# A change to a kernel

A Trainium2 kernel in raw Bass. Each change is traced through the code before it is run; then its result is given, and at the end why.

## The inputs

From the reference program:

~~~python
D_MODEL = 2048
BATCH = 1
SEQ = 512
DEPTH = 1
GRID_W = 64
NA_HEADS = 16
NA_HEAD_DIM = 64
NA_WIDTH = NA_HEADS * NA_HEAD_DIM
NA_WIN_ROWS = 8
NA_WIN_COLS = 16
NA_QBLOCK_COLS = 16
NA_KBLOCK_COLS = NA_QBLOCK_COLS + NA_WIN_COLS
ML_HEADS = 4
ML_HEAD_DIM = 256
ML_WIDTH = ML_HEADS * ML_HEAD_DIM
ML_CHUNK = 128
CONV_WIDTH = 3
D_FF = 5504
LN_EPS = 1e-5
NEG_BIG = -1e30
DEEPNORM_ALPHA = (2 * DEPTH) ** 0.25
DEEPNORM_BETA = (8 * DEPTH) ** -0.25
IN_SIZES = (3 * NA_WIDTH, ML_WIDTH, ML_WIDTH, ML_WIDTH, ML_WIDTH, 4 * ML_HEADS, 2 * D_MODEL)
IN_WIDTH = sum(IN_SIZES)
IN_SPLIT_POINTS = tuple(int(v) for v in np.cumsum(IN_SIZES)[:-1])
kernel_name = "hybrid_natten_mlstm_convglu_deepnorm"
_drawn_inputs = setup_inputs
def setup_inputs(seed: int = 0) -> dict:
    key = jax.random.key(seed)
    ks = jax.random.split(key, 20)
    f32 = jnp.float32
    nrm = lambda k, shape, sc: jax.random.normal(k, shape, f32) * sc
    L = DEPTH
    return {
        "x": nrm(ks[0], (BATCH, SEQ, D_MODEL), 1.0),
        "w_in": nrm(ks[1], (L, D_MODEL, IN_WIDTH), D_MODEL ** -0.5),
        "na_rpb": nrm(ks[2], (L, NA_HEADS, 2 * NA_WIN_ROWS - 1, 2 * NA_WIN_COLS - 1), 0.1),
        "ml_conv_w": nrm(ks[3], (L, CONV_WIDTH, 2 * ML_WIDTH), CONV_WIDTH ** -0.5),
        "ml_conv_b": nrm(ks[4], (L, 2 * ML_WIDTH), 0.02),
        "ml_igate_b": nrm(ks[5], (L, 2 * ML_HEADS), 0.1),
        "ml_fgate_b": jnp.linspace(3.0, 6.0, 2 * ML_HEADS, dtype=f32)[None, :] + nrm(ks[6], (L, 2 * ML_HEADS), 0.1),
        "ml_norm_w": 1.0 + nrm(ks[7], (L, ML_WIDTH), 0.1),
        "w_branch_na": nrm(ks[8], (L, NA_WIDTH, D_MODEL), NA_WIDTH ** -0.5),
        "w_branch_ml": nrm(ks[9], (L, ML_WIDTH, D_MODEL), ML_WIDTH ** -0.5),
        "w_out": nrm(ks[10], (L, D_MODEL, D_MODEL), D_MODEL ** -0.5 * DEEPNORM_BETA),
        "ln1_g": 1.0 + nrm(ks[11], (L, D_MODEL), 0.1),
        "ln1_b": nrm(ks[12], (L, D_MODEL), 0.02),
        "ffn_w_up": nrm(ks[13], (L, D_MODEL, 2 * D_FF), D_MODEL ** -0.5),
        "ffn_conv_w": nrm(ks[14], (L, CONV_WIDTH, D_FF), CONV_WIDTH ** -0.5),
        "ffn_conv_b": nrm(ks[15], (L, D_FF), 0.02),
        "ffn_w_down": nrm(ks[16], (L, D_FF, D_MODEL), D_FF ** -0.5 * DEEPNORM_BETA),
        "ln2_g": 1.0 + nrm(ks[17], (L, D_MODEL), 0.1),
        "ln2_b": nrm(ks[18], (L, D_MODEL), 0.02),
    }
def setup_inputs(seed=0):
    import zlib
    import numpy as np
    out = dict(_drawn_inputs(seed))
    spreads = {}
    factors = {'na_rpb': 8.0,
     'ml_conv_b': 8.0,
     'ml_igate_b': 46.005,
     'ml_norm_w': 3.755,
     'ln1_b': 2.775,
     'ffn_conv_b': 8.0,
     'ln2_b': 2.856}
    for name, (base, spread) in spreads.items():
        noise = np.random.default_rng([zlib.crc32(name.encode()), seed]).standard_normal(out[name].shape)
        drawn = base * np.exp(spread * noise) if base else spread * noise
        out[name] = __import__('jax').numpy.asarray(drawn.astype(out[name].dtype))
    for name, factor in factors.items():
        out[name] = (out[name] * factor).astype(out[name].dtype)
    return out
~~~

## The kernel

This version passes the check below. Parts that the changes do not touch are left out, as marked.

~~~python
import math
import numpy as np
import concourse.bass as bass
from concourse import mybir
from contextlib import ExitStack
F32 = mybir.dt.float32
F32R = mybir.dt.float32r
ACT = mybir.ActivationFunctionType
ALU = mybir.AluOpType
AX = mybir.AxisListType
P = 128
S = 512
D = 2048
KB = D // P
TT = S // P
GRID_W = 64
ROWS = S // GRID_W
# ... lines 18 to 20 left out
STRIP = 8
# ... lines 22 to 26 left out
ML_H = 4
DFF = 5504
FB = DFF // P
G = 8
NG = FB // G
TAIL = FB - NG * G
RPB_R, RPB_C = 15, 31
RPB_HEAD = RPB_R * RPB_C
TABLE = 7 * RPB_C + KCOLS + WIN_COLS
PAD = 16
NEG = -1e30
# ... lines 38 to 43 stand in the diff
U_NA = U_ML + ML_H * 32
U_MG = U_NA + 4 * 24
U_WO = U_MG + 16 * 12
U_FF = U_WO + 4 * KB
U_TL = U_FF + NG * (8 * G + 4 * G)
U_END = U_TL + TAIL * 8 + 4 * TAIL
# ... lines 50 to 52 left out
def build(nc, x, w_in, na_rpb, ml_conv_w, ml_conv_b, ml_igate_b, ml_fgate_b, ml_norm_w, w_bna, w_bml,
          w_out, ln1_g, ln1_b, w_up, ffn_conv_w, ffn_conv_b, w_down, ln2_g, ln2_b, consts, out):
    ctx = ExitStack()
    with ctx:
# ... lines 57 to 63 left out
        whi = sb("whi", [P, HL, 512], 16 * K, F32R)
        wlo = sb("wlo", [P, HL, 512], 24 * K, F32R)
# ... lines 66 to 109 left out
        res = sb("res", [P, TT, D], 96 * K)
        ht_hi = sb("ht_hi", [P, KB, S], 128 * K, F32R)
        ht_lo = sb("ht_lo", [P, KB, S], 160 * K, F32R)
        ac_hi = sb("ac_hi", [P, G, S], 32 * K, F32R)
        ac_lo = sb("ac_lo", [P, G, S], 48 * K, F32R)
        g1b = sb("g1b", [P, D], 64 * K)
        b1b = sb("b1b", [P, D], 72 * K)
        g2b = sb("g2b", [P, D], 80 * K)
        b2b = sb("b2b", [P, D], 88 * K)
# ... lines 119 to 124 left out
        st = sb("st", [P, TT, 4, 6], 204 * K + 640)
        mv = sb("mv", [P, TT, 2], 204 * K + 1024)
        rstd = sb("rstd", [P, TT], 204 * K + 1056)
        nmu = sb("nmu", [P, TT], 204 * K + 1088)
# ... lines 129 to 133 left out
        veps = sb("veps", [P, TT], 204 * K + 1312)
        rpb_pad = nc.dram_tensor("rpb_pad", [PAD + NA_H * RPB_HEAD + PAD], F32)
        rdram = nc.dram_tensor("rdram", [ML_H, 2 * S], F32)
        def blk_of(tile, n):
            return tile[:, :, :].rearrange("p k s -> p (k s)")[:, bass.ds(n * S, S)]
# ... lines 139 to 145 left out
            return ap.rearrange("p (b r e) -> p b r e", r=ROWS, e=STRIP)
        ps = ctx.enter_context(nc.psum_tensor("ps", [P, 8, 512], F32))
        x_in = [sem(f"x_in{n}") for n in range(4)]
        weights_in = [sem(f"weights_in{i}") for i in range(RAW)]
        w_hi_ready, w_lo_ready, unit_used = sem("w_hi_ready"), sem("w_lo_ready"), sem("unit_used")
        names = """act_done cols_done cols_ps const_in conv_a conv_b conv_sg d_free dve_mark e_done em_row exp_fx
# ... lines 152 to 158 stand in the diff
            xt_hi_done xt_lo_done xt_ps y_mul yhi_done ylo_done yna_h yna_l yps_done ypv_done""".split()
        s = {n: sem(n) for n in names}
        STARTS_AT_ONE = """w_done qk_done ylo_done vtr_done y_mul pv_done na_vt_ps mix_done qkt_done pv_free
            free_v free_o na_qk_done yna_l merge_sg wo_free d_free""".split()
        def split_hooks(split):
            return {u: [lambda kb=kb: split(kb) for kb in range(KB - 1) if min(19 + kb // 3, 23) == u] for u in range(19, 24)}
# ... lines 165 to 176 left out
        def _(sp):
            def unit(src, shape, u, n, **dims):
                sp.wait_ge(w_lo_ready, u + n + 1)
                sp.sem_inc(s["sp_mark"], 1)
# ... lines 181 to 183 left out
                sp.dma_start(dst, src).then_inc(weights_in[n % RAW], 16)
# ... lines 185 to 215 left out
            with sp.Fori(0, NG) as g:
                with sp.Fori(0, 2) as i:
                    for c in range(4):
                        for k in range(8):
                            unit(wup[:, 4 * (k % 4):4 * (k % 4) + 4, bass.ds(g * (G * P) + i * 512 + (c * P + DFF * (k // 4)), P)],
                                 "p (k c) -> p k c", U_FF + g * 96 + i * 32, 8 * c + k, k=4)
                with sp.Fori(0, 2) as i:
                    for half in range(2):
                        for k in range(G):
                            unit(w_down[0][bass.ds(g * (G * P) + k * P, P), bass.ds(i * 1024 + half * 512, 512)],
                                 None, U_FF + g * 96 + 64 + i * 16, 8 * half + k)
            for c in range(TAIL):
                for k in range(8):
                    j = NG * G + c
                    first = j * P + DFF * (k // 4)
                    unit(wup[:, 4 * (k % 4):4 * (k % 4) + 4, first:first + P], "p (k c) -> p k c", U_TL, 8 * c + k, k=4)
            for n in range(4):
# ... lines 233 to 248 stand in the diff
            pool.sem_inc(unit_used, HL)
            for n in STARTS_AT_ONE + ["wo_free", "d_free"]:
                pool.sem_inc(s[n], 1)
            pool.sem_inc(s["u_mul"], 4)
            pool.sem_inc(s["act_done"], 2)
            pool.dma_start(tri[:, :, :], consts[:, P:3 * P].rearrange("p (d c) -> p d c", d=2)).then_inc(s["const_in"], 16)
            pool.dma_start(wg[:, :, :], win[:, C_GATE:C_GATE + 16].rearrange("(k p) c -> p k c", p=P)).then_inc(s["wg_in"], 16)
            loads = [(0, PAR_MLW, ml_conv_w[0].rearrange("w (b p) -> w b p", p=P), 3, 16),
                     (0, PAR_MLB, ml_conv_b[0].rearrange("(b p) -> b p", p=P), 0, 16),
                     (0, PAR_NW, ml_norm_w[0].rearrange("(b p) -> b p", p=P), 0, 8),
                     (0, PAR_G1, ln1_g[0].rearrange("(b p) -> b p", p=P), 0, 16),
                     (0, PAR_B1, ln1_b[0].rearrange("(b p) -> b p", p=P), 0, 16),
# ... lines 261 to 263 left out
            for tile, r0, src, w, nb in loads:
                for i in range(max(w, 1)):
                    pool.dma_start(prow[r0 + i * nb:r0 + (i + 1) * nb, tile, :], src[i] if w else src).then_inc(s["par_in"], 16)
# ... lines 267 to 271 left out
            pool.memset(zpad[:, :], 0.0).then_inc(s["pad_zero"], 1)
            pool.wait_ge(s["pad_zero"], 1)
            rp = rpb_pad.ap()
            end = PAD + NA_H * RPB_HEAD
            pool.dma_start(rp[0:PAD].rearrange("(o n) -> o n", o=1), zpad[:, :]).then_inc(s["pad_out"], 16)
            pool.dma_start(rp[end:end + PAD].rearrange("(o n) -> o n", o=1), zpad[:, :]).then_inc(s["pad_out"], 16)
            pool.dma_start(rp[PAD:end].rearrange("(h n) -> h n", h=NA_H),
                           na_rpb[0].rearrange("h r c -> h (r c)")).then_inc(s["pad_out"], 16)
            def load_table(i):
                for b in range(2):
                    for qr in range(ROWS):
                        p0 = (b * ROWS + qr) * STRIP
                        first = PAD + 4 * i * RPB_HEAD + (7 - qr) * RPB_C - STRIP * b - STRIP
                        pool.dma_start(table[p0:p0 + STRIP, :, 0:TABLE],
                                       bass.AP(rpb_pad, first, [[1, STRIP], [RPB_HEAD, 4], [1, TABLE]])).then_inc(s["table_in"], 16)
            pool.memset(ones4[:, :], 1.0).then_inc(s["ones_set"], 1)
            pool.memset(row_a[:, :, :, :], 0.0).then_inc(s["ones_set"], 1)
# ... lines 289 to 291 left out
            pool.wait_ge(s["pad_out"], 48)
# ... lines 293 to 296 left out
            pool.wait_ge(s["cols_done"], 1)
            pool.dma_start(namask[:, :, :], consts[:, 3 * P:3 * P + NJ * 256].rearrange("p (j c) -> p j c", j=NJ)).then_inc(s["mask_in"], 16)
            with pool.Fori(0, ML_H) as h:
                pool.wait_ge(s["w_done"], h * 4 + 1)
                src = bass.AP(rdram, h * (2 * S), [[0, P], [1, 2 * S]])
                pool.dma_start(rbc[:, :, :].rearrange("p d s -> p (d s)"), src).then_inc(s["r_in"], 16)
# ... lines 303 to 314 stand in the diff
            pool.wait_ge(s["ht_ps"], KB)
# ... lines 316 to 326 stand in the diff
                if isinstance(ub, int) and ub + k >= U_END:
                    return
                act.wait_ge(weights_in[k % RAW], (u8 + k // RAW + 1) * 16)
                act.wait_ge(unit_used, ub + k + 1)
                nc.scalar.activation(whi[:, k % HL, :], raw[:, k % RAW, :], ACT.Copy).then_inc(w_hi_ready, 1)
            act.dma_start(ident[:, :], consts[:, 0:P]).then_inc(s["ident_in"], 16)
# ... lines 333 to 348 left out
            def log1p_exp():
                act.wait_ge(s["neg_fx"], 1)
                nc.scalar.activation(ex[:, :, :], ex[:, :, :], ACT.Exp).then_inc(s["exp_fx"], 1)
                act.wait_ge(s["exp_fx"], 1)
                nc.scalar.activation(ex[:, :, :], ex[:, :, :], ACT.Ln, bias=1.0).then_inc(s["log_fx"], 1)
            def exp_minus_m():
                act.wait_ge(s["rows_a"], 1)
                nc.scalar.activation(ex[:, :, :], mrow[:, :, :], ACT.Exp, scale=-1.0).then_inc(s["em_row"], 1)
            def ml_projections(h, hooks, first=0):
                ub, u8 = h * 32 + U_ML, h * 4 + U_ML // 8
                for u in range(32):
                    if u >= first:
                        hi(ub, u8, u + HL)
                    if u % 8 == 7:
                        c = u // 8
                        act.wait_ge(unit_used, ub + (8 * (c + 1) + HL))
                        if c < 2:
                            for b in range(2):
                                blk = h * 2 + (8 * c + b)
                                act.wait_ge(s["qk_done"], h * 4 + ((1 + b if c else 0) + 1))
                                nc.scalar.activation(cv[:, b, :], ps[:, 2 * c + b, :], ACT.Identity,
                                                     scale=par[:, bass.ds(blk + (PAR_MLW + 16), 1)],
                                                     bias=par[:, bass.ds(blk + PAR_MLB, 1)]).then_inc(s["conv_a"], 1)
# ... lines 372 to 381 left out
            def mlstm(h):
# ... lines 383 to 387 left out
                def decay(c):
# ... lines 389 to 393 left out
                    for n, (d, tc, dist, slot) in enumerate(work):
                        src = rmask if dist == 0 else rbc
                        e = nc.scalar.activation(wmat[:, d, slot * P:(slot + 1) * P], src[:, d, tc * P:(tc + 1) * P], ACT.Exp,
                                                 bias=bias_s[:, bass.ds(h + ((d * 4 + c) * 4 + dist) * 4, 1)])
                    e.then_inc(s["e_done"], 1)
                def std():
                    act.wait_ge(s["var_done"], h + 1)
                    nc.scalar.activation(rstd[:, :], veps[:, :], ACT.Sqrt).then_inc(s["std_done"], 1)
# ... lines 402 to 418 left out
                            nc.scalar.activation(strips(nvt[:, b, :]), by_strip(ps[:, b, :]), ACT.Copy).then_inc(s["na_v_done"], 1)
                    do(hooks, u)
            def na_qk(i, pr, hooks):
                ub, u8 = i * 24 + U_NA, i * 3 + U_NA // 8
                b0 = (2, 0)[pr]
                for u in range(8):
# ... lines 425 to 428 left out
                    if u == 3:
                        nc.scalar.activation(strips(qk[:, 0, :]), by_strip(ps[:, b0, :])[:, :, :, ::-1], ACT.Copy,
                                             scale=0.125).then_inc(s["na_qk_done"], 1)
                    if u == 7:
                        nc.scalar.activation(strips(qk[:, 1, :]), by_strip(ps[:, b0 + 1, :]), ACT.Copy).then_inc(s["na_qk_done"], 1)
# ... lines 434 to 493 left out
            nc.scalar.activation(rstd[:, :], veps[:, :], ACT.Sqrt).then_inc(s["ln1_std"], 1)
            def rows(n):
                act.wait_ge(s["ln1_hn"], 1)
                for t in range(2):
                    e = nc.scalar.activation(res[:, t, n * 512:(n + 1) * 512], res[:, t, n * 512:(n + 1) * 512], ACT.Identity,
                                             scale=rstd[:, t:t + 1], bias=nmu[:, t:t + 1])
                e.then_inc(s["hn_cols_a"], 1)
            def h_columns(kb):
                act.wait_ge(s["ht_ps"], kb + 1)
                g1, b1 = par[:, PAR_G1 + kb:PAR_G1 + kb + 1], par[:, PAR_B1 + kb:PAR_B1 + kb + 1]
                if kb % 2:
                    if kb > 2:
                        act.wait_ge(s["ht_lo_d"], kb - 1)
                    nc.scalar.activation(ft[:, 1, :], ps[:, 4 + kb % 4, :], ACT.Identity, scale=g1, bias=b1).then_inc(s["h_own"], 1)
                    act.wait_ge(s["h_own"], (kb + 1) // 2)
                    nc.scalar.activation(ht_hi[:, kb, :], ft[:, 1, :], ACT.Copy).then_inc(s["ht_hi_d"], 1)
                else:
                    nc.scalar.activation(ht_hi[:, kb, :], ps[:, 4 + kb % 4, :], ACT.Identity, scale=g1, bias=b1).then_inc(s["ht_hi_d"], 1)
# ... lines 512 to 519 left out
            def ffn_block(n, c, par_w, par_b, slot):
                act.wait_ge(s["act_done"], n + 1)
                nc.scalar.activation(ft[:, c % 2, :], ps[:, 2 * c, :], ACT.Identity, scale=par_w, bias=par_b).then_inc(s["u_conv"], 1)
                act.wait_ge(s["u_conv2"], n + 1)
                nc.scalar.activation(fg[:, c % 2, :], ft[:, c % 2, :], ACT.Gelu).then_inc(s["u_gelu"], 1)
                act.wait_ge(s["u_mul"], n + 5)
                nc.scalar.activation(blk_of(ac_hi, slot), ft[:, c % 2, :], ACT.Copy).then_inc(s["u_hi"], 1)
            def ffn_up(g, i, hooks):
                for c in range(4):
# ... lines 529 to 532 left out
                    act.wait_ge(unit_used, g * 96 + i * 32 + (U_FF + 8 * (c + 1) + HL))
                    ffn_block(blk, c, par[:, bass.ds(blk + (PAR_FW + FB), 1)], par[:, bass.ds(blk + PAR_FB, 1)],
                              i * 4 + c)
            def ffn_down(g):
                with act.Fori(0, 2) as i:
                    for k in range(16):
                        hi(g * 96 + i * 16 + (U_FF + 64), g * 12 + i * 2 + (U_FF + 64) // 8, k + HL)
# ... lines 540 to 543 left out
            with act.Fori(1, NG) as g:
# ... lines 545 to 547 left out
            for c in range(TAIL):
                for k in range(8):
                    hi(U_TL, U_TL // 8, 8 * c + k + HL)
                blk = NG * G + c
                act.wait_ge(unit_used, U_TL + 8 * (c + 1) + HL)
                ffn_block(blk, c, par[:, PAR_FW + FB + blk:PAR_FW + FB + blk + 1], par[:, PAR_FB + blk:PAR_FB + blk + 1],
# ... lines 554 to 564 stand in the diff
                if isinstance(ub, int) and ub + k >= U_END:
                    return
                dve.wait_ge(w_hi_ready, ub + k + 1)
                nc.vector.tensor_tensor(wlo[:, k % HL, :], raw[:, k % RAW, :], whi[:, k % HL, :].bitcast(F32),
                                        ALU.subtract).then_inc(w_lo_ready, 1)
            def do(hooks, u):
                for step in hooks.get(u, ()):
                    step()
            for n in range(4):
                for kb in range(4 * n, 4 * n + 4):
                    dve.wait_ge(s["xt_hi_done"], kb + 1)
                    nc.vector.tensor_tensor(xt_lo[:, kb, :], ps[:, 4 + kb % 4, :], xt_hi[:, kb, :].bitcast(F32),
                                            ALU.subtract).then_inc(s["xt_lo_done"], 1)
# ... lines 578 to 585 left out
            def gate_weights():
                dve.wait_ge(s["wg_hi_done"], 1)
                nc.vector.tensor_tensor(apart(wg_lo), together(wg), apart(wg_hi).bitcast(F32), ALU.subtract).then_inc(s["wg_lo_done"], 1)
            def gate_inputs():
                dve.wait_ge(s["gb_in"], 64)
                dve.wait_ge(s["ones_set"], 2)
# ... lines 592 to 597 left out
                nc.vector.scalar_tensor_tensor(ex[:, :, :], fx[:, :, :], -1.0, fx[:, :, :], ALU.mult, ALU.min).then_inc(s["neg_fx"], 1)
# ... lines 599 to 605 left out
            def chunk_sums(d):
                for c in range(4):
                    cs = slice(c * P, (c + 1) * P)
# ... lines 609 to 611 left out
            def exponents(d, dist):
                for c in range(4):
                    tc = c + dist if d == 0 else c - dist
                    if 0 <= tc < 4:
                        mid = tc - 1 if d == 0 else tc + 1
                        at = mid * P + P - 1 if d == 0 else mid * P
                        cs = slice(c * P, (c + 1) * P)
# ... lines 619 to 730 left out
            def softmax(i, pr, at):
                def shifted(hh):
# ... lines 733 to 736 left out
                    for j in range(NJ):
                        shift = KSTART[j] - QCOLS * j + WIN_COLS
                        head = table[:, 2 * pr + hh, shift:shift + 1]
                        bias = bass.AP(head.tensor, head.offset, [list(head.ap[0]), [STRIP, 4], [RPB_C, ROWS], [1, STRIP]])
# ... lines 741 to 746 left out
                    nc.vector.tensor_scalar(smax[:, hh, :], smax[:, hh, :], -1.0, None, ALU.mult).then_inc(s["smx_done"], 1)
                def divided(hh):
# ... lines 749 to 753 left out
                    ins.then_inc(s["p_done"], 1)
                return {at: [lambda: shifted(0)], at + 1: [lambda: shifted(1)], at + 2: [lambda: divided(0)],
                        at + 3: [lambda: divided(1)]}
            def y_out(i, pr):
                dve.wait_ge(s["yna_h"], i * 2 + (pr + 1))
                at = i * 2 + pr
                nc.vector.tensor_tensor(by_strip(blk_of(yna_lo, at)), strips(ps[:, 4, :])[:, :, :, ::-1],
                                        by_strip(blk_of(yna_hi, at).bitcast(F32)), ALU.subtract).then_inc(s["yna_l"], 1)
# ... lines 762 to 777 left out
            link = Chain(dve, s["link_mg"])
            def merge(i, hooks):
                link.loop(i * 2)
                ub = i * 24 + U_MG
                for half in range(2):
                    for k in range(12):
                        lo(ub, 12 * half + k + HL)
                        do(hooks, 12 * half + k)
                    dve.wait_ge(unit_used, ub + (12 * (half + 1) + HL))
                    dve.wait_ge(s["merge_sg"], i * 2 + (half + 2))
                    nc.vector.tensor_tensor(mt[:, 0, :], ps[:, 3, :], mg[:, 0, :], ALU.mult)
                    link(nc.vector.tensor_tensor(mt[:, 1, :], ps[:, 2, :], mg[:, 1, :], ALU.mult))
                    nc.vector.tensor_tensor(blk_of(mixed, i * 2 + half), mt[:, 0, :], mt[:, 1, :],
                                            ALU.add).then_inc(s["mix_done"], 1)
            merge(0, plus({0: [lambda: y_out(3, 0)]}, softmax(3, 1, 1), {9: [lambda: y_out(3, 1)]}))
            with dve.Fori(1, KB // 2 - 1) as i:
                merge(i, {})
            def mixed_lo(kb):
                dve.wait_ge(s["mxhi_done"], kb + 1)
                nc.vector.tensor_tensor(mx_lo[:, kb, :], mixed[:, kb, :], mx_hi[:, kb, :].bitcast(F32),
# ... lines 798 to 810 stand in the diff
                        ins = nc.vector.scalar_tensor_tensor(res[:, t, at], res[:, t, at], ALPHA, ps[:, 4 - 4 * half + t, :],
                                                             ALU.mult, ALU.add)
                    ins.then_inc(s["wo_free"], 1)
                    dve.wait_ge(s["wo_free"], i * 2 + (half + 2) + 1)
                    for t in range(TT):
                        ins = nc.vector.bn_stats(st[:, t, :, :].rearrange("p n c -> p (n c)")[:, bass.ds(i * 12 + half * 6, 6)], res[:, t, at])
                    link(ins)
            link = Chain(dve, s["link_ff"])
            def norm_stats(var, std, ready):
                for t in range(TT):
                    ins = nc.vector.bn_aggr(mv[:, t, :], st[:, t, :, :].rearrange("p a b -> p (a b)"))
                link(ins)
                nc.vector.tensor_scalar(veps[:, :], mv[:, :, 1], EPS, None, ALU.add).then_inc(var, 1)
                dve.wait_ge(std, 1)
                link(nc.vector.reciprocal(rstd[:, :], rstd[:, :]))
                nc.vector.scalar_tensor_tensor(nmu[:, :], mv[:, :, 0], -1.0, rstd[:, :], ALU.mult, ALU.mult).then_inc(ready, 1)
            norm_stats(s["ln1_var"], s["ln1_std"], s["ln1_hn"])
# ... lines 828 to 834 left out
            def h_columns(kb):
# ... lines 836 to 841 left out
                nc.vector.tensor_tensor(ht_lo[:, kb, :], ft[:, kb % 2, :], ht_hi[:, kb, :].bitcast(F32), ALU.subtract).then_inc(s["ht_lo_d"], 1)
# ... lines 843 to 846 left out
            link = Chain(dve, s["link_u"])
            def ffn_block(n, c, w0, w2, slot):
# ... lines 849 to 851 left out
                nc.vector.scalar_tensor_tensor(f[:, 0:S - 1], pg[:, 1:S], w2, f[:, 0:S - 1], ALU.mult, ALU.add).then_inc(s["u_conv2"], 1)
                dve.wait_ge(s["u_gelu"], n + 1)
                nc.vector.tensor_tensor(f, ps[:, 2 * c + 1, :], fg[:, c % 2, :], ALU.mult).then_inc(s["u_mul"], 1)
                dve.wait_ge(s["u_hi"], n + 1)
                nc.vector.tensor_tensor(blk_of(ac_lo, slot), ft[:, c % 2, :], blk_of(ac_hi, slot).bitcast(F32),
                                        ALU.subtract).then_inc(s["act_done"], 1)
            def accumulate(n_cols, b0):
                for t in range(TT):
                    ins = nc.vector.tensor_tensor(res[:, t, n_cols], res[:, t, n_cols], ps[:, b0 + t, :], ALU.add)
                ins.then_inc(s["d_free"], 1)
# ... lines 862 to 870 left out
            def ffn_down(g):
                with dve.Fori(0, 2) as i:
                    for half in range(2):
                        for k in range(8):
                            lo(g * 96 + i * 16 + (U_FF + 64), 8 * half + k + HL)
                        dve.wait_ge(unit_used, g * 96 + i * 16 + (U_FF + 64 + 8 * (half + 1) + HL))
                        accumulate(bass.ds(i * 1024 + half * 512, 512), 4 * half)
# ... lines 878 to 880 left out
            dve.wait_ge(s["res_acc"], TT)
            ffn_down(0)
            with dve.Fori(1, NG) as g:
                with dve.Fori(0, 2) as i:
                    ffn_up(g, i, {})
                ffn_down(g)
            link.loop(NG * 8)
            for c in range(TAIL):
                for k in range(8):
                    lo(U_TL, 8 * c + k + HL)
# ... lines 891 to 897 stand in the diff
                accumulate(slice(n * 512, (n + 1) * 512), 4 * (n % 2))
                dve.wait_ge(s["d_free"], 4 * NG + n + 2 + 1)
                for t in range(TT):
                    ins = nc.vector.bn_stats(st[:, t, n, :], res[:, t, n * 512:(n + 1) * 512])
# ... lines 902 to 914 stand in the diff
            def transpose(o, i, rows=P):
                return nc.tensor.transpose(o, i, ident[0:rows, 0:rows])
            def unit_ready(ub, k):
                pe.wait_ge(w_lo_ready, ub + k + 1 + RAW)
            def three(o, a_hi, a_lo, b_hi, b_lo, first, last):
                mm(o, a_hi, b_hi, start=first, stop=False)
                mm(o, a_hi, b_lo, start=False, stop=False)
                return mm(o, a_lo, b_hi, start=False, stop=last)
            def two_by_two(ub, k, ko, bank, act_hi, act_lo):
                unit_ready(ub, k)
                for kk in range(2):
                    for o in range(2):
                        cols = slice((2 * kk + o) * P, (2 * kk + o + 1) * P)
                        kb = 2 * ko + kk
                        last = three(ps[:, bank + o, :], whi[:, k % HL, cols], wlo[:, k % HL, cols],
                                     act_hi[:, kb, :], act_lo[:, kb, :], kb == 0, kb == KB - 1)
                last.then_inc(unit_used, 1)
            def four_by_one(ub, k, kq, n_kb, o, act_hi, act_lo):
                unit_ready(ub, k)
                for kk in range(4):
                    kb = 4 * kq + kk
                    cols = slice(kk * P, (kk + 1) * P)
                    last = three(o, whi[:, k % HL, cols], wlo[:, k % HL, cols], act_hi[:, kb, :], act_lo[:, kb, :],
                                 kb == 0, kb == n_kb - 1)
                last.then_inc(unit_used, 1)
            def one_by_four(ub, k, kb, n_kb, bank, act_hi, act_lo):
                unit_ready(ub, k)
                for t in range(TT):
                    ts = slice(t * P, (t + 1) * P)
                    last = three(ps[:, bank + t, :], act_hi[:, kb, ts], act_lo[:, kb, ts],
                                 whi[:, k % HL, :], wlo[:, k % HL, :], kb == 0, kb == n_kb - 1)
                last.then_inc(unit_used, 1)
# ... lines 947 to 949 left out
            def x_columns(n):
                pe.wait_ge(x_in[n], 16)
                for kb in range(4 * n, 4 * n + 4):
                    if kb >= 4:
                        pe.wait_ge(s["xt_lo_done"], kb - 3)
                    for t in range(TT):
                        last = transpose(ps[:, 4 + kb % 4, t * P:(t + 1) * P], x_tok[:, t, kb * P:(kb + 1) * P])
                    last.then_inc(s["xt_ps"], 1)
            def columns():
                pe.wait_ge(s["par_in"], 16 * 11)
                pe.wait_ge(s["xt_lo_done"], KB)
                for i, w in enumerate((PAR_B1 + 16, 2 * FB, 2 * FB)):
                    last = transpose(ps[:, 7, i * P:i * P + w], prow[0:w, i, :], w)
                last.then_inc(s["par_ps"], 1)
            def gates():
                pe.wait_ge(s["wg_lo_done"], 1)
                pe.wait_ge(s["par_done"], 1)
                for kb in range(KB):
                    last = three(ps[:, 4, :], wg_hi[:, kb, :], wg_lo[:, kb, :], xt_hi[:, kb, :], xt_lo[:, kb, :],
                                 kb == 0, kb == KB - 1)
                last.then_inc(s["gate_rows"], 1)
            def exponent_columns():
                pe.wait_ge(s["rows_a"], 1)
                pe.wait_ge(s["em_row"], 1)
                for d in range(2):
                    for c in range(4):
                        cs = slice(c * P, (c + 1) * P)
# ... lines 977 to 980 left out
                        last = transpose(ps[:, 4, at:at + 4], ex[:, d, cs], ML_H)
# ... lines 982 to 990 left out
            def mlstm(h):
                def v_token_major():
                    pe.wait_ge(s["free_v"], h + 2)
                    pe.wait_ge(s["y_mul"], h * 2 + 1)
                    for b in range(2):
                        for c in range(TT):
                            last = transpose(ps[:, 4 + c // 2, (c % 2) * 256 + b * P:(c % 2) * 256 + (b + 1) * P],
                                             vt[:, b, c * P:(c + 1) * P])
                    last.then_inc(s["vtr_done"], 1)
                def scores(c):
# ... lines 1001 to 1005 left out
                    for b in range(2):
                        last = mm(ps[:, 6 + c % 2, :], kt[:, b, c * P:(c + 1) * P], qt[:, b, :], start=b == 0, stop=b == 1)
                    last.then_inc(s["qkt_done"], 1)
                def values(tc):
# ... lines 1010 to 1015 left out
                    for d in range(2):
                        cs = list(range(tc + 1)) if d == 0 else list(range(tc, 4))
                        for c in cs:
                            slot = (0, 4, 7, 9)[c] + tc - c if d == 0 else (0, 1, 3, 6)[c] + tc
                            last = mm(ps[:, b0 + d, 0:257], wmat[:, d, slot * P:(slot + 1) * P], vtok[:, c, 0:257],
                                      start=c == cs[0], stop=c == cs[-1])
                    last.then_inc(s["pv_done"], 1)
                def y_feature_major():
                    pe.wait_ge(s["hn_done"], h + 1)
                    for b in range(2):
                        for tc in range(4):
                            last = transpose(ps[:, 4 + b, tc * P:(tc + 1) * P], htok[:, tc, b * P:(b + 1) * P])
# ... lines 1028 to 1053 left out
            def v_tiles(i):
# ... lines 1055 to 1057 left out
                for t in range(7):
                    first = P * t if t < 4 else ROWS * STRIP + P * (t - 4)
                    for pr in range(2):
                        last = transpose(ps[:, 4 + t // 2, (t % 2) * 256 + pr * P:(t % 2) * 256 + (pr + 1) * P],
                                         nvt[:, pr, first:first + P])
                last.then_inc(s["na_vt_ps"], 1)
            def attend(i, pr, at):
                def na_scores():
# ... lines 1066 to 1068 left out
                    for hh in range(2):
                        hp = slice(64 * hh, 64 * hh + 64)
                        for j in range(NJ):
                            last = mm(ps[:, 4 + 2 * hh + j // 2, (j % 2) * 256:(j % 2) * 256 + 256],
# ... lines 1073 to 1075 left out
                def probabilities(hh):
                    pe.wait_ge(s["p_done"], i * 4 + (2 * pr + hh + 1))
                    for j in range(NJ):
                        for half in range(2):
                            last = transpose(ps[:, 4 + 2 * hh + j // 2, (2 * (j % 2) + half) * P:(2 * (j % 2) + half + 1) * P],
# ... lines 1081 to 1083 left out
            def na_values(i, pr):
                for hh in range(2):
                    pe.wait_ge(s["pt_done"], i * 4 + (2 * pr + hh + 1))
                    for j in range(NJ):
                        tiles = ((0, 1), (4, 5), (5, 6), (2, 3))[j]
                        for half in range(2):
                            last = mm(ps[64 * hh:64 * hh + 64, 4, j * P:(j + 1) * P],
# ... lines 1091 to 1128 left out
            with pe.Fori(0, 2) as i:
                for half in range(2):
                    pe.wait_ge(s["wo_free"], i * 2 + half + 1)
                    for k in range(KB):
                        pe.wait_ge(s["mxlo_done"], k + 1)
                        one_by_four(i * 32 + U_WO, 16 * half + k, k, KB, 4 - 4 * half, mx_hi, mx_lo)
            def h_columns(kb):
# ... lines 1136 to 1139 left out
                for t in range(TT):
                    last = transpose(ps[:, 4 + kb % 4, t * P:(t + 1) * P], res[:, t, kb * P:(kb + 1) * P])
                last.then_inc(s["ht_ps"], 1)
            def ffn_up(g, i, hooks):
                for c in range(4):
                    pe.wait_ge(s["d_free"], g * 4 + c // 2 + 1)
                    pe.wait_ge(s["u_mul"], g * 8 + i * 4 + (c + 1))
# ... lines 1147 to 1151 left out
            def ffn_down(g):
                with pe.Fori(0, 2) as i:
                    for half in range(2):
                        pe.wait_ge(s["u_mul"], g * 8 + (10, 12)[half])
                        pe.wait_ge(s["d_free"], g * 4 + i * 2 + half + 1)
                        for k in range(G):
                            pe.wait_ge(s["act_done"], g * 8 + (k + 3))
                            one_by_four(g * 96 + i * 16 + (U_FF + 64), 8 * half + k, k, G, 4 * half, ac_hi, ac_lo)
# ... lines 1160 to 1164 left out
            ffn_down(0)
            with pe.Fori(1, NG) as g:
                with pe.Fori(0, 2) as i:
                    ffn_up(g, i, {})
                ffn_down(g)
            for c in range(TAIL):
# ... lines 1171 to 1182 stand in the diff
    c = np.zeros((P, 3 * P + NJ * 256), np.float32)
    c[:, 0:P] = np.eye(P)
    a, b = np.arange(P)[:, None], np.arange(P)[None, :]
    c[:, P:2 * P] = np.where(a <= b, 0.0, NEG)
    c[:, 2 * P:3 * P] = np.where(a >= b, 0.0, NEG)
    for j in range(NJ):
# ... lines 1189 to 1210 left out
~~~

## The check

Each version is built for the chip and then run in the instruction-level simulator with its race detector on. The run must end, and the outputs must be finite and agree with the reference within bounds. A version can fail by a data race, a semaphore race, a deadlock, NaN or inf, wrong values, a read of memory that it has not written, or a refusal by the build. The simulator fills memory that was never written with NaN and refuses most reads of bytes that still belong to an earlier tile.

## Change 1, to the kernel above

~~~diff
--- before.py
+++ after.py
@@ -38,6 +38,8 @@
 EPS = 1e-5
 ALPHA = 2 ** 0.25
 RAW, HL = 8, 4
+POOL_HALVES = ((0, 0), (0, 1), (1, 1))
+DVE_HALVES = ((1, 0), (2, 0), (2, 1), (3, 0), (3, 1))
 C_MLQ, C_MLK, C_MLV, C_MLO = 3072, 4096, 5120, 6144
 C_GATE, C_MERGE = 7168, 7184
 U_ML = 0
@@ -152,7 +154,7 @@
             free_o free_v gate_rows gb_bc gb_in hn_cols_a hn_cols_v h_own link_h hn_done ident_in hn_rows ht_hi_d ht_lo_d
             ht_ps in_consts link_conv link_ff link_mg link_ml link_na link_pool link_u link_wo link_x link_y
             ln1_hn ln1_std ln1_var ln2_hn ln2_std ln2_var ln2_y ln2_y_pool log_fx mask_in merge_sg mix_done mxhi_done
-            mxlo_done na_qk_done na_v7 na_v_done na_vt_ps neg_fx ones_set out_done p_done pad_out pad_zero
+            mxlo_done na_qk_done na_v7 na_v_done na_vt_ps neg_fx ones_set out_done out_done_pool tile_sums p_done pad_out pad_zero
             par_done par_in par_ps pexp_done pt_done pt_ps pv_done pv_free qk_done qkt_done r_in res_acc
             res_in rmask_done rows_a rscr_out s_done smx_done sp_mark std_done table_in u_conv u_conv2
             u_gelu u_hi u_mul var_done vtok_done vtr_done w_done wg_hi_done wg_in wg_lo_done wg_zero wo_free
@@ -233,16 +235,11 @@
                 for k in range(TAIL):
                     j = NG * G + k
                     unit(w_down[0][j * P:(j + 1) * P, n * 512:(n + 1) * 512], None, U_TL, 8 * TAIL + n * TAIL + k)
-            def out_half(t, half):
+            for n, (t, half) in enumerate(DVE_HALVES):
                 cs = slice(half * 1024, (half + 1) * 1024)
+                sp.wait_ge(s["ln2_y"], n + 1)
                 sp.dma_start(out[0, t * P:(t + 1) * P, cs], res[:, t, cs]).then_inc(s["out_done"], 16)
-            for n in range(2 * (TT - 1)):
-                sp.wait_ge(s["ln2_y"], n + 1)
-                out_half(n // 2, n % 2)
-                if n in (3, 4):
-                    sp.wait_ge(s["ln2_y_pool"], n - 2)
-                    out_half(TT - 1, n - 3)
-            sp.wait_ge(s["out_done"], 16 * 2 * TT)
+            sp.wait_ge(s["out_done"], 16 * len(DVE_HALVES))
         @block.gpsimd
         def _(pool):
             pool.sem_inc(w_lo_ready, RAW)
@@ -303,12 +300,14 @@
             for i in range(1, 4):
                 pool.wait_ge(s["smx_done"], 4 * i)
                 load_table(i)
-            pool.wait_ge(unit_used, U_WO + HL)
-            pool.dma_start(res[:, :, :], x[0].rearrange("(t p) c -> p t c", p=P)).then_inc(s["res_in"], 16)
+            for n in range(4):
+                pool.wait_ge(unit_used, U_WO + 10 * n + HL)
+                pool.dma_start(res[:, :, n * 512:(n + 1) * 512],
+                               x[0].rearrange("(t p) c -> p t c", p=P)[:, :, n * 512:(n + 1) * 512]).then_inc(s["res_in"], 16)
             pool.wait_ge(unit_used, U_FF + HL)
-            for tile, src in ((g1b, ln1_g), (b1b, ln1_b), (g2b, ln2_g), (b2b, ln2_b)):
+            for tile, src in ((g1b, ln1_g), (b1b, ln1_b)):
                 pool.dma_start(tile[:, :], bass.AP(src.tensor, 0, [[0, P], [1, D]])).then_inc(s["gb_bc"], 16)
-            pool.wait_ge(s["gb_bc"], 64)
+            pool.wait_ge(s["gb_bc"], 32)
             link = Chain(pool, s["link_pool"])
             link(nc.gpsimd.tensor_scalar(g1b[:, :], g1b[:, :], ALPHA, None, ALU.mult))
             link(nc.gpsimd.tensor_scalar(b1b[:, :], b1b[:, :], ALPHA, None, ALU.mult))
@@ -316,11 +315,14 @@
             for t in range(TT):
                 link(nc.gpsimd.tensor_tensor(res[:, t, :], res[:, t, :], g1b[:, :], ALU.mult))
                 nc.gpsimd.tensor_tensor(res[:, t, :], res[:, t, :], b1b[:, :], ALU.add).then_inc(s["res_acc"], 1)
-            pool.wait_ge(s["hn_rows"], 1)
-            for half in range(2):
-                last = res[:, TT - 1, half * 1024:(half + 1) * 1024]
-                link(nc.gpsimd.tensor_tensor(last, last, g2b[:, half * 1024:(half + 1) * 1024], ALU.mult))
-                nc.gpsimd.tensor_tensor(last, last, b2b[:, half * 1024:(half + 1) * 1024], ALU.add).then_inc(s["ln2_y_pool"], 1)
+            for tile, src in ((g2b, ln2_g), (b2b, ln2_b)):
+                pool.dma_start(tile[:, :], bass.AP(src.tensor, 0, [[0, P], [1, D]])).then_inc(s["gb_bc"], 16)
+            pool.wait_ge(s["gb_bc"], 64)
+            for n, (t, half) in enumerate(POOL_HALVES):
+                pool.wait_ge(s["hn_rows"], n + 1)
+                cs = slice(half * 1024, (half + 1) * 1024)
+                link(nc.gpsimd.tensor_tensor(res[:, t, cs], res[:, t, cs], g2b[:, cs], ALU.mult))
+                nc.gpsimd.tensor_tensor(res[:, t, cs], res[:, t, cs], b2b[:, cs], ALU.add).then_inc(s["ln2_y_pool"], 1)
         @block.scalar
         def _(act):
             def hi(ub, u8, k):
@@ -554,11 +556,27 @@
                           c)
             for k in range(4 * TAIL):
                 hi(U_TL, U_TL // 8, 8 * TAIL + k + HL)
-            act.wait_ge(s["ln2_var"], 1)
-            nc.scalar.activation(rstd[:, :], veps[:, :], ACT.Sqrt).then_inc(s["ln2_std"], 1)
-            act.wait_ge(s["ln2_hn"], 1)
-            nc.scalar.activation(res[:, TT - 1, :], res[:, TT - 1, :], ACT.Identity, scale=rstd[:, TT - 1:TT],
-                                 bias=nmu[:, TT - 1:TT]).then_inc(s["hn_rows"], 1)
+            def std(t):
+                act.wait_ge(s["ln2_var"], t + 1)
+                nc.scalar.activation(rstd[:, t:t + 1], veps[:, t:t + 1], ACT.Sqrt).then_inc(s["ln2_std"], 1)
+            def rows_out(n):
+                t, half = POOL_HALVES[n]
+                cs = slice(half * 1024, (half + 1) * 1024)
+                act.wait_ge(s["ln2_hn"], t + 1)
+                nc.scalar.activation(res[:, t, cs], res[:, t, cs], ACT.Identity, scale=rstd[:, t:t + 1],
+                                     bias=nmu[:, t:t + 1]).then_inc(s["hn_rows"], 1)
+            std(0)
+            rows_out(0)
+            std(1)
+            rows_out(1)
+            std(2)
+            rows_out(2)
+            std(3)
+            for n, (t, half) in enumerate(POOL_HALVES):
+                cs = slice(half * 1024, (half + 1) * 1024)
+                act.wait_ge(s["ln2_y_pool"], n + 1)
+                act.dma_start(out[0, t * P:(t + 1) * P, cs], res[:, t, cs]).then_inc(s["out_done_pool"], 16)
+            act.wait_ge(s["out_done_pool"], 16 * len(POOL_HALVES))
         @block.vector
         def _(dve):
             def lo(ub, k):
@@ -798,13 +816,13 @@
                                         ALU.subtract).then_inc(s["mxlo_done"], 1)
             merge(KB // 2 - 1, split_hooks(mixed_lo))
             mixed_lo(KB - 1)
-            dve.wait_ge(s["res_in"], 16)
             link = Chain(dve, s["link_wo"])
             with dve.Fori(0, 2) as i:
                 link.loop(i * 2)
                 for half in range(2):
                     for k in range(KB):
                         lo(i * 32 + U_WO, 16 * half + k + HL)
+                    dve.wait_ge(s["res_in"], i * 32 + 16 * (half + 1))
                     dve.wait_ge(unit_used, i * 32 + (U_WO + 16 * (half + 1) + HL))
                     for t in range(TT):
                         at = bass.ds(i * 1024 + half * 512, 512)
@@ -891,7 +909,7 @@
                 blk = NG * G + c
                 ffn_block(blk, c, par[:, PAR_FW + blk:PAR_FW + blk + 1], par[:, PAR_FW + 2 * FB + blk:PAR_FW + 2 * FB + blk + 1],
                           c)
-            for n in range(4):
+            for n in range(3):
                 for k in range(TAIL):
                     lo(U_TL, 8 * TAIL + n * TAIL + k + HL)
                 dve.wait_ge(unit_used, U_TL + 8 * TAIL + TAIL * (n + 1) + HL)
@@ -902,13 +920,37 @@
                 link(ins)
             link = Chain(dve, s["link_y"])
             dve.wait_ge(s["gb_bc"], 64)
-            norm_stats(s["ln2_var"], s["ln2_std"], s["ln2_hn"])
-            for t in range(TT - 1):
-                for half in range(2):
-                    cs = slice(half * 1024, (half + 1) * 1024)
-                    link(nc.vector.scalar_tensor_tensor(res[:, t, cs], res[:, t, cs], mv[:, t, 0:1], g2b[:, cs], ALU.subtract, ALU.mult))
-                    nc.vector.scalar_tensor_tensor(res[:, t, cs], res[:, t, cs], rstd[:, t:t + 1], b2b[:, cs],
-                                                   ALU.mult, ALU.add).then_inc(s["ln2_y"], 1)
+            def stats(t):
+                last = res[:, t, 3 * 512:4 * 512]
+                dve.wait_ge(s["tile_sums"], t + 1)
+                link(nc.vector.tensor_tensor(last, last, ps[:, 4 + t, :], ALU.add))
+                link(nc.vector.bn_stats(st[:, t, 3, :], last))
+                link(nc.vector.bn_aggr(mv[:, t, :], st[:, t, :, :].rearrange("p a b -> p (a b)")))
+                nc.vector.tensor_scalar(veps[:, t:t + 1], mv[:, t, 1:2], EPS, None, ALU.add).then_inc(s["ln2_var"], 1)
+            def inverse(t):
+                dve.wait_ge(s["ln2_std"], t + 1)
+                link(nc.vector.reciprocal(rstd[:, t:t + 1], rstd[:, t:t + 1]))
+                if t in [tile for tile, _ in POOL_HALVES]:
+                    nc.vector.scalar_tensor_tensor(nmu[:, t:t + 1], mv[:, t, 0:1], -1.0, rstd[:, t:t + 1],
+                                                   ALU.mult, ALU.mult).then_inc(s["ln2_hn"], 1)
+            def rows_out(n):
+                t, half = DVE_HALVES[n]
+                cs = slice(half * 1024, (half + 1) * 1024)
+                link(nc.vector.scalar_tensor_tensor(res[:, t, cs], res[:, t, cs], mv[:, t, 0:1], g2b[:, cs], ALU.subtract, ALU.mult))
+                nc.vector.scalar_tensor_tensor(res[:, t, cs], res[:, t, cs], rstd[:, t:t + 1], b2b[:, cs],
+                                               ALU.mult, ALU.add).then_inc(s["ln2_y"], 1)
+            stats(0)
+            inverse(0)
+            stats(1)
+            inverse(1)
+            stats(2)
+            rows_out(0)
+            inverse(2)
+            stats(3)
+            rows_out(1)
+            inverse(3)
+            for n in range(2, 5):
+                rows_out(n)
         @block.tensor
         def _(pe):
             mm = nc.tensor.matmul
@@ -1171,12 +1213,21 @@
                 pe.wait_ge(s["d_free"], NG * 4 + c // 2 + 1)
                 for k in range(8):
                     four_by_one(U_TL, 8 * c + k, k % 4, KB, ps[:, 2 * c + k // 4, :], ht_hi, ht_lo)
-            for n in range(4):
-                pe.wait_ge(s["u_mul"], NG * 8 + 4 + (2, 3)[n % 2] if n < 2 else NG * 8 + 7)
+            for n in range(3):
+                pe.wait_ge(s["u_mul"], NG * 8 + (6, 7, 7)[n])
                 pe.wait_ge(s["d_free"], NG * 4 + n + 1)
                 for k in range(TAIL):
                     pe.wait_ge(s["act_done"], NG * 8 + k + 3)
                     one_by_four(U_TL, 8 * TAIL + n * TAIL + k, k, TAIL, 4 * (n % 2), ac_hi, ac_lo)
+            pe.wait_ge(s["d_free"], NG * 4 + 4)
+            unit_ready(U_END - 1, 0)
+            for t in range(TT):
+                ts = slice(t * P, (t + 1) * P)
+                for k in range(TAIL):
+                    slot = (8 * TAIL + 3 * TAIL + k) % HL
+                    last = three(ps[:, 4 + t, :], ac_hi[:, k, ts], ac_lo[:, k, ts], whi[:, slot, :], wlo[:, slot, :],
+                                 k == 0, k == TAIL - 1)
+                last.then_inc(s["tile_sums"], 1)
 _INS = ["x", "w_in", "na_rpb", "ml_conv_w", "ml_conv_b", "ml_igate_b", "ml_fgate_b", "ml_norm_w", "w_branch_na",
         "w_branch_ml", "w_out", "ln1_g", "ln1_b", "ffn_w_up", "ffn_conv_w", "ffn_conv_b", "ffn_w_down", "ln2_g", "ln2_b"]
 def shape_constants():
~~~

### Trace

1. The diff, in order.
 - Constants: POOL_HALVES has 3 (tile, half) pairs and DVE_HALVES has 5.
 - Names: `out_done_pool` and `tile_sums` are added.
 - SP: five output DMAs, gated on `ln2_y`.
 - Pool: one `res` load becomes four column loads on `res_in`. The `g2b`/`b2b` loads move behind the `res_acc` loop. Three halves are finished on Pool.
 - Act: `std(t)` per tile, `rows_out(n)`, three output DMAs.
 - DVE: `res_in` waits move into the w_out loop, the tail runs `range(3)`, and the norm is done per tile.
 - PE: the fourth column block of the tail is done tile by tile in banks 4 to 7, signalling `tile_sums`.

2. Tail unit numbers. DFF=5504 gives FB=43, G=8, NG=5, TAIL=3. U_END = U_TL+24+12 = U_TL+36. PE's `range(3)` uses k = 24..32, so 33, 34 and 35 remain. Does DVE still make their low parts with one loop trip fewer? In `lo(U_TL, 8 * TAIL + n * TAIL + k + HL)`, n=0 gives 28,29,30, n=1 gives 31,32,33 and n=2 gives 34,35,36. The last returns by `ub + k >= U_END`. All 36 are made. PE's `unit_ready(U_END - 1, 0)` waits for U_END+RAW, and Pool's initial `sem_inc(w_lo_ready, RAW)` supplies RAW, so the wait means every unit. Slots are 33%4=1, 2, 3, which match `k % HL` in the writers.

3. Can that block? Act's `hi` of unit 35 waits for `unit_used` ≥ U_TL+36. With the initial HL=4, that means units through 31 are consumed. PE consumes 31 in n=2, whose `d_free` wait needs only DVE's n=0. DVE's n=2 wait is U_TL+24+9+4, i.e. units through 32, which PE does increment. The missing increments for 33..35 have no printed waiter: SP's `unit` waits on `w_lo_ready`. No cycle.

4. PSUM in the tail. `d_free` starts at 2 (it is in STARTS_AT_ONE and in the added list). The down loops add 4·NG, so DVE's n=0 brings NG*4+3 and n=1 brings NG*4+4. Column block n=1 used banks 4..7. PE's `pe.wait_ge(s["d_free"], NG * 4 + 4)` therefore follows the reads of banks 4..7. Block n=2 sits in banks 0..3. Each bank 4+t opens with `k == 0`, closes at k=2, and the last matmul carries `tile_sums`. DVE reads bank 4+t only after t+1, while PE writes a later bank. `ac_hi`/`ac_lo` for k=0..2 were covered by the `act_done` waits of the preceding loop on PE. This closes.

5. Per-tile norm. `stats(0)` adds, takes bn_stats, then bn_aggr, each linked; veps raises `ln2_var` to 1. Act's `std(0)` writes `rstd[:, 0:1]`, `inverse(0)` waits for `ln2_std` 1, and `ln2_hn` becomes 1 after nmu. Tile 1 brings `ln2_hn` to 2. Tiles 2 and 3 do not raise it. Act's `rows_out(0)` and `(1)` have t=0 and wait for 1; `rows_out(2)` has t=1 and waits for 2. Both counts are reached.
 The cross order: DVE `inverse(1)` needs `std(1)`, which Act runs after `rows_out(0)`, needing only `ln2_hn` 1. `inverse(2)` needs `std(2)`, behind `rows_out(1)`. `inverse(3)` needs `std(3)`, behind `rows_out(2)`, whose `ln2_hn` 2 is already there. No deadlock. The body of Chain is left out; the linked form matches how dependent results are ordered elsewhere.

6. Shared `res` bytes at the end. Act and Pool take (0,0), (0,1), (1,1); DVE takes (1,0), (2,0), (2,1), (3,0), (3,1). The eight are disjoint and complete. Pool waits for `hn_rows` n+1. Act's DMAs wait for `ln2_y_pool` n+1, SP's for `ln2_y` n+1. Totals 48 and 80 are waited on before the end. `mv`, `rstd` and `nmu` are touched in per-tile columns, so `std(2)` on Act and `rows_out(0)` on DVE meet no common byte.

7. `gb_bc`. Only two DMAs exist when Pool waits for 32, so that wait is the full total. The next two are issued later, and both Pool and DVE wait for 64, again a total. Every count can be met only by all DMAs issued up to it. The `g2b`/`b2b` destinations (80K..96K) are loaded later than before, and all printed readers come after 64.

8. The `res` load. Pool issues:
 - DMA 0 after `unit_used` ≥ U_WO+4, DMA 1 after U_WO+14, DMA 2 after U_WO+24, DMA 3 after U_WO+34.
 All add 16 to the one semaphore `res_in`. Between them Pool waits only on `unit_used`; there is no wait on `res_in`.
 DVE waits `i * 32 + 16 * (half + 1)`: 16, 32, 48, 64.
 Question: when DVE waits for 16, can only DMA 0 be outstanding?

9. Hand run for i=0, half=0. DVE issues `lo` of units 4..19 before it reaches `dve.wait_ge(s["res_in"], 16)`. PE's w_out waits are `wo_free` ≥ 1 and ≥ 2; `wo_free` starts at 2. So PE can consume units 0..19 with no evacuation. `unit_used` then reaches U_WO+20+4 = U_WO+24. That opens the gates of both DMA 1 (U_WO+14) and DMA 2 (U_WO+24) while DVE is still standing at `res_in` ≥ 16. Nothing in this path depends on DMA 0 having landed: PE reads `mx_hi`, `mx_lo` and the weights, not `res`. DMAs 0, 1 and 2 may therefore be in flight together on one semaphore.

10. Does one queue order them? All four come from Pool. The Trainium skill's "DMA: Bandwidth & Descriptors" states that a DMA's 16 increments come from engines that finish independently, and that with two DMAs in flight on one semaphore a wait at a multiple of 16 can pass before the earlier DMA has landed; one semaphore per in-flight slot is needed. The same page says two DMAs through one engine or queue are not ordered. So the wait for 16 can be met by increments of DMA 1 or 2, and DVE would read `res[:, t, 0:512]` in `scalar_tensor_tensor` before DMA 0's data is in. Does `unit_used` ≥ U_WO+16+4 help? It speaks for PE only.

11. The later waits. For 32, DMA 2 may be outstanding beside DMA 1, by the same count. For 48, DMA 3's gate U_WO+34 is units through 29. DVE makes the low parts up to 19+16=35 before that wait, and PE's i=1 half=1 needs `wo_free` ≥ 4, which DVE's second evacuation gives. DMA 3 can be out beside DMA 2. Only the wait for 64 is a total. The removed single wait for 16 was the total of its one DMA. Some other loads consumed piecemeal use separate semaphores: `x_in[n]` and `weights_in[n % RAW]`.

12. Could the `res_in` waits hang instead? DMA 1 needs 10 units, DMA 2 needs 20, DMA 3 needs 30. DVE's low parts before the corresponding waits reach 35, 35 and 35 for i=1 half=0 and 19, 35 for i=0. Each gate is passable, so no deadlock arises.

13. Weighing. The PE tail, the per-tile norm and the output split close on counts. The remaining fault is step 9: intermediate waits on `res_in` with several unordered DMAs adding to it. The ambiguous wait is structural, since no dependency puts DMA 0's completion before DMA 1's issue, though with slow PE units the data may land in time. A detector that examines order rather than timing meets the ambiguous semaphore at DVE's first `res_in` wait, ahead of any tail code. The resulting unordered read of `res` is its consequence. The forecast is a semaphore race; the doubt is whether the simulator treats increments from one Pool queue as ordered.

Verdict before the run: it fails with a semaphore race (chance of passing: 24 in 100).

### Result

The version failed with a semaphore race.

~~~text
SemaphoreRace: DVE (I-5987) waits for semaphore $191 res_in >= 16, which can be met by Pool (I-1924) (incremented it to 16) and also by Pool (I-1926) (incremented it to 32): on hardware the wait may pass after either.
~~~

## Trying a fix

Steps 8 to 10 found this fault. The message's `res_in >= 16` is DVE's first wait of the w_out loop; I-1924 and I-1926 are Pool's first two column loads, counted to 16 and 32. Pool must see each load's full count before it issues the next.

~~~diff
--- before.py
+++ after.py
@@ -305,4 +305,5 @@
                 pool.dma_start(res[:, :, n * 512:(n + 1) * 512],
                                x[0].rearrange("(t p) c -> p t c", p=P)[:, :, n * 512:(n + 1) * 512]).then_inc(s["res_in"], 16)
+                pool.wait_ge(s["res_in"], 16 * (n + 1))
             pool.wait_ge(unit_used, U_FF + HL)
             for tile, src in ((g1b, ln1_g), (b1b, ln1_b)):
~~~

Each load's increments now come after those of every earlier load, so DVE's waits for 16, 32, 48 and 64 each name one set of completed loads. Pool's new waits depend only on loads already issued, and the gates on `unit_used` stay passable, so no deadlock arises. No bytes or semaphores are added. The risk left is a fault in the per-tile tail that the first one hid; its counts and its split of `res` close in the printed lines. Chance of passing: 86 in 100.

The patched version passed the check.

The run confirms the cure; the patched version was not run on a chip. It gives up the overlap among the four `res` loads and keeps the rest of the change. "Pool must see each load's full count" is too strong: a semaphore for each load would also do. The wait after the fourth load is more than the fault needs, as no later load adds to `res_in`. The tail passed as part of the whole version.

## Why change 1 failed

A wait at an intermediate multiple of 16 names one set of completed DMAs only if each increment it does not count is ordered after the wait, or after the increments it counts. The gate on `unit_used` in front of the second load, U_WO+14, gives neither order for DVE's wait for 16, and nor does the third load's, U_WO+24. Both can open while DVE still stands at that wait. The rule about increments from engines that finish independently is in the Trainium skill's DMA page. The earlier kernel had one load and waited for its total. By the same page a chip could be harmed: DVE could read `res` columns before they land (not run).

The trace in hindsight. The forecast was right; steps 8 to 10 decided it. False steps:
- Step 11: "DVE makes the low parts up to 19+16=35 before that wait". Before the wait for 48, i=1 half=0 has issued `lo` through unit 51; 35 belongs to the wait for 32. The fourth load's gate, U_WO+34, can therefore already open before the wait for 32.
- Step 12: "reach 35, 35 and 35 for i=1 half=0". Before the four waits DVE has reached 19, 35, 51 and 67. The absence of a deadlock still follows, and the patched version ran to its end.

Step 5 rested on the left-out body of Chain, and so did the fix's forecast that the tail is sound. The result settles step 13's doubt: increments from one Pool queue are not taken as ordered.

To carry over. When one DMA is split into several on the same semaphore and the consumer waits for intermediate multiples of 16, check what orders each later DMA's increments. It is enough that the issuer waits for the earlier DMAs' full count before it issues the next, or that it issues the next only after the consumer's wait has passed; otherwise give each DMA its own semaphore. A gate on another semaphore helps only if it cannot open before one of those two events, and the gates on `unit_used` here can open earlier.
